# A change to a kernel

A Trainium2 kernel in Tile. Each change is traced through the code before it is run; then its result is given, and at the end why.

## The inputs

From the reference program:

~~~python
D_MODEL = 1024
BATCH = 1
SEQ = 1024
DEPTH = 2
CHUNK = 64
N_EVEN = (DEPTH + 1) // 2
N_ODD = DEPTH // 2
NORM_EPS = 1e-6
RW_WIDTH = D_MODEL // 2
RW_HEAD = 64
RW_HEADS = RW_WIDTH // RW_HEAD
RW_DECAY_LORA = 64
RW_AAA_LORA = 64
RW_GATE_LORA = 128
RW_COLS = 3 * RW_WIDTH + RW_DECAY_LORA + RW_AAA_LORA + RW_GATE_LORA
RW_LN_EPS = 64e-5
MB_WIDTH = D_MODEL // 2
MB_HEAD = 64
MB_HEADS = MB_WIDTH // MB_HEAD
MB_GROUPS = 2
MB_STATE = 128
MB_CONV = 4
MB_CONV_CH = MB_WIDTH + 2 * MB_GROUPS * MB_STATE
MB_COLS = MB_WIDTH + MB_CONV_CH + MB_HEADS
MB_NORM_EPS = 1e-5
EVEN_COLS = RW_COLS + MB_COLS
EVEN_OUT = RW_WIDTH + MB_WIDTH
ML_HEADS = 8
ML_V_WIDTH = D_MODEL
ML_QK_WIDTH = D_MODEL // 2
ML_DV = ML_V_WIDTH // ML_HEADS
ML_DQK = ML_QK_WIDTH // ML_HEADS
ML_GATE_CAP = 15.0
ODD_COLS = 2 * ML_QK_WIDTH + 2 * ML_V_WIDTH + 2 * ML_HEADS
N_MEM = 256
XA_HEADS = 4
XA_HEAD = D_MODEL // XA_HEADS
D_FF = 4 * D_MODEL
kernel_name = 'hybrid_rwkv7_mamba2_mlstm_trunk'
~~~

The reference program's inputs, by name, type and shape:

~~~text
x: float32 [1, 1024, 1024]
mem: float32 [1, 256, 1024]
norm_mix_pre: float32 [2, 1024]
norm_mix_post: float32 [2, 1024]
norm_xa_pre: float32 [2, 1024]
norm_xa_post: float32 [2, 1024]
norm_mem: float32 [2, 1024]
norm_ff_pre: float32 [2, 1024]
norm_ff_post: float32 [2, 1024]
xa_wq: float32 [2, 1024, 1024]
xa_wk: float32 [2, 1024, 1024]
xa_wv: float32 [2, 1024, 1024]
xa_wo: float32 [2, 1024, 1024]
ff_up: float32 [2, 1024, 4096]
ff_down: float32 [2, 4096, 1024]
ev_w_in: float32 [1, 1024, 3336]
ev_w_out: float32 [1, 1024, 1024]
rw_mu: float32 [1, 1792]
rw_w0: float32 [1, 512]
rw_w2: float32 [1, 64, 512]
rw_a0: float32 [1, 512]
rw_a2: float32 [1, 64, 512]
rw_g2: float32 [1, 128, 512]
rw_k_k: float32 [1, 512]
rw_k_a: float32 [1, 512]
rw_r_k: float32 [1, 8, 64]
rw_ln_w: float32 [1, 512]
rw_ln_b: float32 [1, 512]
mb_conv_w: float32 [1, 4, 1024]
mb_conv_b: float32 [1, 1024]
mb_dt_bias: float32 [1, 8]
mb_A_log: float32 [1, 8]
mb_D: float32 [1, 8]
mb_norm_w: float32 [1, 512]
ml_w_in: float32 [1, 1024, 3088]
ml_w_out: float32 [1, 1024, 1024]
ml_b_gates: float32 [1, 16]
ml_norm_w: float32 [1, 1024]
~~~

## The kernel

This version passes the check below. Parts that the changes do not touch are left out, as marked.

~~~python
import math
from contextlib import ExitStack
import numpy as np
import concourse.bass as bass
import concourse.tile as tile
from concourse import mybir
from concourse._compat import with_exitstack
F32 = mybir.dt.float32
F32R = mybir.dt.float32r
AF = mybir.ActivationFunctionType
ALU = mybir.AluOpType
P = 128
T = 1024
D = 1024
NT = T // P
NK = D // P
CH = 64
NCH = T // CH
# ... lines 19 to 27 left out
def const_table():
# ... lines 29 to 41 left out
    c[:, C_I64:C_I64 + CH] = s[:, None] == t[None, :]
# ... lines 43 to 61 stand in the diff
        self.pc = self.cp.tile([P, Q_N], F32, name="pc")
        nc.sync.dma_start(self.pc[:], A["pcols"])
        self.nh = self.cp.tile([P, 8], F32, name="nh")
        nc.gpsimd.memset(self.nh[:], -0.5)
        self.ident = self.ct[:, C_ID:C_ID + P]
        self.bones = self.ct[:, C_ONE:C_ONE + P]
    def n(self, s):
# ... lines 69 to 138 stand in the diff
        self.tick()
    def split(self, hi, lo, src):
        self.nc.scalar.activation(hi, src, AF.Copy)
        self.nc.vector.tensor_tensor(lo, src, hi.bitcast(F32), ALU.subtract)
# ... lines 143 to 163 left out
        def get(i):
            while len(got) <= min(i + ahead, len(specs) - 1):
                s = specs[len(got)]
                got.append(self.weights(**s) if isinstance(s, dict) else self.weights(s))
            w, got[i] = got[i], None
            return w
        return get
    def fm_half(self, ps, w, xt, h):
        sl = slice(512 * h, 512 * h + 512)
# ... lines 173 to 197 left out
        self.nc.scalar.activation(junk, src, AF.Square, accum_out=ss[:])
        return self.rstd(ss[:], n, NORM_EPS)
    def gain(self, row):
        g = self.ed.tile([P, D], F32, name=self.n("gain"), tag="gain", bufs=2)
# ... lines 202 to 210 left out
    def prenorm(self, x, gain, xn=None):
        if xn is None:
            xn = self.ed.tile([P, D], F32, name=self.n("xn"), tag="xn")[:]
        r = self.rms(x[:], xn)
        self.nc.vector.scalar_tensor_tensor(xn, x[:], r[:], gain[:], ALU.mult, ALU.mult)
        return xn
    def postnorm(self, ps, xsrc, xdst, gain, y=None):
        nc = self.nc
        xo = self.ed.tile([P, D], F32, name=self.n("xo"), tag="xo")
# ... lines 220 to 225 left out
        nc.sync.dma_start(xdst, xo[:])
        return xo
    def load_norm(self, src, gain, tiles, cond, free, done):
        yield cond
# ... lines 230 to 243 stand in the diff
        nc, A = self.nc, self.A
        p1, p2 = pools
        g = self.gain(A["norm_mem"][l])
        mh, ml = [p1.tile([P, NK, 256], F32R, name=self.n(s), tag=s) for s in ("mh", "ml")]
        done = [0]
        for mt in range(2):
            sl = slice(128 * mt, 128 * mt + 128)
            self.bg(self.load_norm(A["mem"][0, sl, :], g, lambda sl=sl: (mh[:, :, sl], ml[:, :, sl]), lambda: 0.0, lambda: True, done))
# ... lines 252 to 260 stand in the diff
        for i in range(2):
            ps = [self.psd() for _ in range(2)]
# ... lines 263 to 269 left out
            th, tl = [p1.tile([P, NK, 256], F32R, name=self.n(s), tag=f"{s}{i}") for s in ("th", "tl")]
            for mt in range(2):
                kv = p2.tile([P, D], F32, name=self.n("kv"), tag="kv")
                sc = 1.0 if i else 1.0 / 16
                if mt:
                    nc.scalar.activation(kv[:], ps[mt][:], AF.Copy, scale=sc)
# ... lines 276 to 282 stand in the diff
            self.until(lambda: cnt[1] >= 2 * i + 2)
            for h in range(4):
                w = [ws(16 + 8 * i + 2 * h), ws(17 + 8 * i + 2 * h)]
                for mt in range(2):
# ... lines 287 to 293 left out
                    if i:
                        o = p2.tile([P, 2, 1024], F32R, name=self.n("mo"), tag="mo")
                        self.split(o[:, 0, :], o[:, 1, :], ps[:])
                        nc.sync.dma_start(VP[2 * h + mt], o[:].bitcast(F32))
                    else:
# ... lines 299 to 311 stand in the diff
        nc.vector.scalar_tensor_tensor(out[:, 1:], ps[:, :T - 1], self.pc[:, Q_MU + col:Q_MU + col + 1], out[:, 1:], ALU.mult, ALU.add)
    def newton(self, x, y, u, eng=None):
# ... lines 314 to 318 left out
    def rw_pair(self, p, km, rm, vm, lora, wa, rm64, pool, pt, S):
        nc, pc = self.nc, self.pc
        mul, add = ALU.mult, ALU.add
# ... lines 322 to 329 stand in the diff
                ps = self.psm()
                self.mm(ps[:], wa[rows, 128 * p:128 * p + 128], lora[rows, sl])
                nc.scalar.activation(dst[:, sl], ps[:], AF.Sigmoid, bias=col(q))
        nc.scalar.activation(sq[:], km[:], AF.Square, scale=col(Q_KK))
        L = nt("xo")
        v3 = lambda x: x.rearrange("p (c t) -> p c t", t=CH)
# ... lines 336 to 342 stand in the diff
            nc.vector.tensor_scalar(sq[:, sl], ps[:], 1e-24, None, ALU.max)
        y = nt("xn")
        u = pt.tile([P, T], F32, name=self.n("u"), tag="tmp")
        nc.scalar.activation(y[:], sq[:], AF.Ln)
        nc.scalar.activation(y[:], y[:], AF.Exp, scale=-0.5)
        ar = pool.tile([P, 2, T], F32, name=self.n("ar"), tag="ar")
        eP = ar[:, 1, :]
        nc.scalar.activation(eP, L[:], AF.Exp, scale=-CDEC)
# ... lines 351 to 363 stand in the diff
        nc.gpsimd.tensor_tensor(eP, rm[:], eP, mul)
# ... lines 365 to 371 stand in the diff
        self.km_free[0] += 1
        D4 = S["FM"]
        for i, x in enumerate((bt, kt, ar[:, 0, :], vm)):
# ... lines 375 to 377 left out
        st = [pool.tile([P, NCH, 2, CH], F32, name=self.n(s), tag=s) for s in ("bk", "av")]
        for i, s in enumerate(st):
            for j in range(2):
# ... lines 381 to 387 stand in the diff
            self.mm(ps[:], rkw[:], k2[:, sl])
            nc.vector.tensor_tensor(bv[:, sl], ps[:], vm[:, sl], mul)
        self.vm_free[0] += 1
        nc.sync.dma_start(S["BV"][:, :, p, :].rearrange("w p t -> p w t"), bv[:].rearrange("p (w t) -> p w t", t=P))
# ... lines 392 to 398 stand in the diff
                    s = slice(CH * j, CH * j + CH)
                    cc = 4 * g + c
                    self.mm(pss[j][:, P * c:P * c + P], st[0][s, cc].rearrange("p a t -> p (a t)"), ar[s, :, CH * cc:CH * cc + CH])
            AB = pt.tile([P, 2, 4, P], F32, name=self.n("AB"), tag="tmp")
# ... lines 403 to 411 left out
                nc.sync.dma_start(S["TM"][i, cg, :, p, :].rearrange("c p t -> p c t"), tm[:])
# ... lines 413 to 419 stand in the diff
            for j in range(2):
                src = S["ABK"][:, CH * j:CH * j + CH, 2 * q + a, j, :]
                r0 = 64 * a + 32 * j
                for b in range(2):
# ... lines 424 to 430 stand in the diff
            if i < 8 and i % 4 == 1 or i >= 8:
                pr = pt.tile([P, B, B], F32, name=self.n("pr"), tag="tmp")
            pv = pr[:, :i, :i]
# ... lines 434 to 440 stand in the diff
                for j in range(2):
                    r0 = 64 * a + 32 * j
                    for b in range(2):
# ... lines 444 to 450 stand in the diff
        w, x = divmod(c, 2)
        cs = slice(CH * x, CH * x + CH)
        NB = 2
# ... lines 454 to 460 stand in the diff
            self.yw = pool.tile([P, 4, P], F32, name=self.n("yw"), tag="yw")
        ar, yw = self.ar, self.yw
        AB = pool.tile([P, 4, 2, P], F32, name=self.n("cAB"), tag="cAB")
        nc.sync.dma_start(AB[:], S["ABK"][c])
        BK = pool.tile([P, 4, 2, CH], F32, name=self.n("cBK"), tag="cBK")
        nc.sync.dma_start(BK[:].rearrange("p a j t -> p a (j t)"), S["TM"][0, c])
        UV = pool.tile([P, 4, 2, CH], F32, name=self.n("cUV"), tag="cUV")
        nc.sync.dma_start(UV[:].rearrange("p a j t -> p a (j t)"), S["TM"][1, c])
# ... lines 469 to 475 stand in the diff
        pv2 = q4(ps2[:, :256])
        for a, j, s, o in heads:
            self.mm(pv[s, a], AB[s, a, j, 0:CH], Tn[s, a])
        for a, j, s, o in heads:
            self.mm(pv2[s, a], AB[o, a, j, 0:CH], UV[o, a, j])
        X = nt("cX", 1)
# ... lines 482 to 494 stand in the diff
            ps = self.psm()
            pv = q4(ps[:, :256])
            for a, j, s, o in heads:
# ... lines 498 to 504 stand in the diff
            self.mm(pv[s, a], TT[s, a], R[s, a])
        nc.scalar.copy(UV[0:CH, :, 0, :], pv[0:CH])
        nc.vector.tensor_copy(UV[CH:, :, 1, :], pv[CH:])
        if S0 is not None:
            ps2 = self.psm()
            pv2 = q4(ps2[:, :256])
# ... lines 511 to 517 stand in the diff
            for a, j, s, o in heads:
                self.mm(pv[s, a], BK[:, a, j], UV[:, a, j])
            S1 = pool.tile([P, 4, CH], F32, name=self.n("S"), tag="S")
            pcb = self.PC[:, :, c].unsqueeze(2).broadcast_to([P, 4, CH])
            if S0 is None:
                nc.vector.tensor_tensor(S1[:], pv, pcb, mul)
            else:
# ... lines 525 to 531 stand in the diff
            self.mm(pv[s, a], UV[:, a, j], AB[:, a, j, CH:])
        if S0 is not None:
            nc.vector.tensor_tensor(yw[:, :, cs], yw[:, :, cs], pv, add)
        else:
# ... lines 536 to 547 stand in the diff
        nc.sync.dma_start(bv, S["BV"][w].rearrange("p a t -> p (a t)"))
        ps = self.psm()
# ... lines 550 to 556 stand in the diff
        nc.scalar.activation(y, sq, AF.Ln)
        nc.scalar.activation(y, y, AF.Exp, scale=-0.5)
        nc.vector.tensor_tensor(yc, yc, y, mul)
        nc.vector.tensor_tensor(y, y, y, mul)
        nc.vector.tensor_tensor(y, y, sq, mul)
        nc.vector.tensor_scalar(y, y, -0.5, 1.5, mul, add)
        nc.vector.tensor_tensor(yc, yc, y, mul)
        for a in range(4):
# ... lines 565 to 571 stand in the diff
        nc.vector.tensor_tensor(yc, yc, ps[:], mul)
        nc.sync.dma_start(S["YR"][w], yc)
        self.rp_done[0] += 1
    def yts(self, w):
        if w not in self.yt:
            self.yt[w] = [self.yp.tile([P, NK, P], F32R, name=self.n(s), tag=s) for s in ("yth", "ytl")]
            self.yt_n[w] = 0
# ... lines 579 to 585 stand in the diff
        col = lambda k: pc[:, Q_CW + 4 * i + k:Q_CW + 4 * i + k + 1]
# ... lines 587 to 618 left out
        ts = slice(P * t, P * t + P)
# ... lines 620 to 628 left out
    def mb_window(self, w, S, Db, pool):
        nc, ct = self.nc, self.ct
        mul, add, sub = ALU.mult, ALU.add, ALU.subtract
# ... lines 632 to 636 left out
        xbc = pool.tile([P, 8, P], F32, name=self.n("xbc"), tag="xbc", bufs=1)
# ... lines 638 to 640 left out
        aB = self.wr.tile([P, 8, P], F32, name=self.n("aB"), tag="wr")
        ad = S["AD"][0, :, ws]
# ... lines 643 to 649 stand in the diff
        aT = self.sm.tile([P, 2, 8], F32, name=self.n("aT"), tag="aT")
# ... lines 651 to 662 left out
        Bt = pool.tile([P, 2, P], F32, name=self.n("Bt"), tag="Bt", bufs=1)
# ... lines 664 to 667 left out
        G = self.wr.tile([P, 8, P], F32, name=self.n("G"), tag="wr")
# ... lines 669 to 675 left out
        nc.scalar.activation(ea[:, 0, :], aT[:, 0, :], AF.Exp)
        nc.vector.tensor_tensor(ea[:, 1, :], aB[:, :, P - 1], aT[:, 0, :], sub)
        nc.scalar.activation(ea[:, 1, :], ea[:, 1, :], AF.Exp)
# ... lines 679 to 685 stand in the diff
            for g in range(2):
                c = slice(256 * g, 256 * g + 256)
                self.mm(ps[:, c], Bt[:, g, :], xde[:, c])
# ... lines 689 to 712 left out
        for g in range(2):
            c = slice(256 * g, 256 * g + 256)
            nc.scalar.activation(jk[:, c], y[:, c], AF.Square, accum_out=ss[:, g:g + 1])
        r = self.rstd(ss[:], 256, MB_EPS, 2)
# ... lines 717 to 726 stand in the diff
        yt = self.yts(w)
        self.split(yt[0][:, 4:8, :], yt[1][:, 4:8, :], ps[:].rearrange("p (k t) -> p k t", t=P))
        self.split(yt[0][:, 0:4, :], yt[1][:, 0:4, :], yr[:].rearrange("p (k t) -> p k t", t=P))
# ... lines 730 to 732 left out
        ts = slice(P * w, P * w + P)
        yt = self.yt.pop(w)
# ... lines 735 to 741 left out
    def mixer0(self, xt, near, sides, prev, x_in, x_out, cond):
        nc, A, pc = self.nc, self.A, self.pc
        S = {"FM": self.scratch([4, P, 4, T]), "AR": self.scratch([NT, P, 4, 2, P]), "BV": self.scratch([NT, P, 4, P]),
             "ABK": self.scratch([NCH, P, 4, 2, P]), "TM": self.scratch([2, NCH, P, 4, P]), "T": self.scratch([2, NCH, P, 4, CH]),
# ... lines 746 to 754 stand in the diff
        pt = self.pool(near, "tmp", 2, sides[0])
# ... lines 756 to 761 left out
        sgd = pq.tile([P, T], F32, name="sgd")
# ... lines 763 to 782 left out
        lora = p1.tile([P, T], F32, name="lora")
# ... lines 784 to 795 left out
            g2 = p.tile([P, 512], F32, name="g2", bufs=1)
# ... lines 797 to 838 left out
    def mix_end(self, l, near, far, sides, pw, src, scales, x_in, x_out):
        wo = self.w8(pw)
        n = [0]
        def load():
# ... lines 843 to 856 stand in the diff
    def ml_gates(self, ps, pool, S):
        nc, pc = self.nc, self.pc
        mul, add, sub = ALU.mult, ALU.add, ALU.subtract
        nt = lambda s, n=8: pool.tile([n, T], F32, name=self.n(s), tag=s, bufs=1)
        gs = nt("gs", 40)
        bg = self.sm.tile([40, 1], F32, name=self.n("bg"), tag="bg")
# ... lines 863 to 875 left out
        rm = nt("rm")
# ... lines 877 to 900 left out
    def ml_window(self, w, S, pool):
        nc, ct = self.nc, self.ct
        mul, add = ALU.mult, ALU.add
        ws = slice(P * w, P * w + P)
        yield lambda: 0.0 if self.mw_done[0] >= w - 1 else None
        qk = pool.tile([P, 2, 4, P], F32, name=self.n("qk"), tag="qk")
        nc.sync.dma_start(qk[:], S["QK"][w])
        v1 = pool.tile([P, 8, P + 1], F32, name=self.n("v1"), tag="v1")
        nc.gpsimd.memset(v1[:, :, P:P + 1], 1.0)
        nc.sync.dma_start(v1[:, :, 0:P], S["V"][w].rearrange("p (h v) -> p h v", h=8))
        G = pool.tile([P, 8, P], F32, name=self.n("G"), tag="G")
        ap = S["G"][0, :, ws]
        nc.sync.dma_start(G[:], bass.AP(ap.tensor, ap.offset, [[0, P], [T, 8], [1, P]]))
        sib = pool.tile([P, 4, P], F32, name=self.n("sib"), tag="sib")
        for j in range(2):
            ap = S["G"][1, j:8, ws]
# ... lines 917 to 924 stand in the diff
# ... lines 925 to 931 left out
        qs = pool.tile([P, 4, P], F32, name=self.n("qs"), tag="qs", bufs=1)
# ... lines 933 to 936 left out
        for a in range(4):
            self.tr(ps[:, P * a:P * a + P], qk[:, 1, a, :])
# ... lines 939 to 945 stand in the diff
            self.mm(pss[h % 2][:, P * i:P * i + P], qk[hs(h), 1, i, :], qk[hs(h), 0, i, :])
        for g, ps in enumerate(pss):
            gv = G[:, g:8:2, :]
# ... lines 949 to 951 left out
        if w < NT - 1:
            C1 = pool.tile([P, 4, P + 1], F32, name=self.n("C"), tag="C")
            for g0, gn in ((0, 2), (2, 2)):
# ... lines 955 to 962 left out
                else:
                    for i in range(gn):
# ... lines 965 to 972 stand in the diff
# ... lines 973 to 989 left out
        for h in range(8):
            nc.scalar.activation(G[:, h, :], y[:, h, :], AF.Square, accum_out=ss[:, h:h + 1])
# ... lines 992 to 999 stand in the diff
        self.mw_done[0] += 1
    def mixer1(self, xt, near, sides, prev, x_in, x_out, cond):
        nc, A, pc = self.nc, self.A, self.pc
# ... lines 1003 to 1009 stand in the diff
        def gates(raw):
            rv = raw[:].rearrange("p (k c) -> p k c", c=P)
            nc.sync.dma_start(rv[:, :, 0:8], A["ml_g"][:, :, 0:8])
# ... lines 1013 to 1055 left out
        done, hl = [0], []
# ... lines 1057 to 1068 left out
    def xattn(self, l, near, sides, pw, xa, x_in, x_out, KP, VP):
        nc, A = self.nc, self.A
        pq, done, hl, used = xa
# ... lines 1072 to 1078 left out
        def pt(t):
# ... lines 1080 to 1091 stand in the diff
            pss = [self.psd() for t in ts]
            for k in range(NK):
                for t, ps in zip(ts, pss):
                    for hh in range(2):
                        sl = slice(512 * hh, 512 * hh + 512)
# ... lines 1097 to 1099 left out
        for t in range(NT):
# ... lines 1101 to 1112 left out
            pr.append(self.wr.tile([P, 1024], F32, name=self.n("p"), tag="wr") if t < 2 else p1.tile([P, 1024], F32, name=self.n("p"), tag=f"p{t}"))
            for h4 in range(4):
                c = slice(256 * h4, 256 * h4 + 256)
                nc.scalar.activation(pr[t][:, c], ps[:, c], AF.Exp, bias=mx[:, h4:h4 + 1], accum_out=sm[:, h4:h4 + 1])
            rs = self.sm.tile([P, 4], F32, name=self.n("rs"), tag="rs")
# ... lines 1118 to 1124 stand in the diff
        g_post = self.gain(A["norm_xa_post"][l])
        g_ff = self.gain(A["norm_ff_pre"][l])
        fin = [0]
# ... lines 1128 to 1134 stand in the diff
                sl = slice(512 * hh, 512 * hh + 512)
                for k in range(NK):
                    self.mm3(ps[:, sl], (h[:, k, :], lo[:, k, :]), (vp[k][0][:, sl], vp[k][1][:, sl]), k == 0, k == NK - 1)
            if t + 2 < NT:
# ... lines 1139 to 1145 stand in the diff
    def mlp(self, l, xt, qx, side, x_in, x_out, cond, l_next=None):
        nc, A = self.nc, self.A
        NC = 16
        KC = 4096 // NC // P
        ca, ctx = ExitStack(), ExitStack()
# ... lines 1151 to 1160 left out
        fin = [0]
# ... lines 1162 to 1179 left out
        def add(ps, t, h, c):
            sl = slice(512 * h, 512 * h + 512)
            if c == 0:
                nc.vector.tensor_copy(acc[:, t, sl], ps[:])
            else:
                nc.vector.tensor_tensor(acc[:, t, sl], ps[:], acc[:, t, sl], ALU.add)
        def finish(t):
            ts = slice(P * t, P * t + P)
            yield lambda: 0.0 if l_next is None or fin[0] >= t - 1 else None
# ... lines 1189 to 1195 stand in the diff
            wd = wds(c)
            nxt = up(c + 1)
            for t in range(NT):
# ... lines 1199 to 1206 left out
        xt_next = g_next = None
# ... lines 1208 to 1210 left out
        th = [(t, h) for t in range(NT) for h in range(2)]
# ... lines 1212 to 1228 left out
        return xt_next, lambda n=NT: fin[0] >= n, ca
    def run(self, out):
        A, nc = self.A, self.nc
        KP = [self.scratch([NK, P, 2, 1024]) for _ in range(2)]
        VP = [self.scratch([NK, P, 2, 1024]) for _ in range(2)]
        xs = [A["x"][0]] + [self.scratch([T, D]) for _ in range(5)] + [out[0]]
        near = ExitStack()
        xt = self.xtp(self.pool(near, "xt", 1, "left"))
        with ExitStack() as ctx:
            self.wb = self.pool(ctx, "wb", 4, "right")
            pools = self.pool(ctx, "mp", 1, "right"), self.pool(ctx, "mq", 2, "right")
            g = self.gain(A["norm_mix_pre"][0])
            done = [0]
            for l in range(2):
                self.memside(l, KP[l], VP[l], pools)
                if l == 0:
                    for t in range(NT):
                        ts = slice(P * t, P * t + P)
                        self.bg(self.load_norm(A["x"][0, ts, :], g, lambda ts=ts: (xt[0][:, :, ts], xt[1][:, :, ts]),
                                               lambda t=t: 0.0 if done[0] > t - 2 else None, lambda: True, done))
            self.drain()
        cond = lambda n=NT: done[0] >= n
        prev = ExitStack()
        for l in range(2):
            sides = ("left", "right")[::1 - 2 * l]
            near, pw, xa = (self.mixer0, self.mixer1)[l](xt, near, sides, prev, xs[3 * l], xs[3 * l + 1], cond)
            xt, qx, far, cond = self.xattn(l, near, sides, pw, xa, xs[3 * l + 1], xs[3 * l + 2], KP[l], VP[l])
            xt, cond, prev = self.mlp(l, xt, qx, sides[0], xs[3 * l + 2], xs[3 * l + 3], cond, 1 if l == 0 else None)
            near = far
        prev.close()
        near.close()
# ... lines 1260 to 1305 left out
~~~

## The check

Each version is built for the chip and then run in the instruction-level simulator with its race detector on. The run must end, and the outputs must be finite and agree with the reference within bounds. A version can fail by a data race, a semaphore race, a deadlock, NaN or inf, wrong values, a read of memory that it has not written, or a refusal by the build. The simulator fills memory that was never written with NaN and refuses most reads of bytes that still belong to an earlier tile. Tile gives a tile its slot at its first write; tiles of one tag take their slots in the order in which the code first writes them, while other ready work may be reordered; a deadlock over slots is found when the kernel is built.

## Change 1, to the kernel above

~~~diff
--- before.py
+++ after.py
@@ -43,19 +43,140 @@
     return c
 def row_bcast(ap, n, parts=P):
     return bass.AP(ap.tensor, ap.offset, [[0, parts], [1, n]])
+class Plan:
+    def __init__(self):
+        self.t = dict.fromkeys(("pe", "act", "dve", "pool", "sync", "swq"), 0.0)
+        self.writes, self.reads, self.base = {}, {}, {}
+        self.psum, self.dram = set(), set()
+        self.table = None
+    def span(self, ap):
+        dims = list(ap.ap)
+        lo = ap.offset
+        if ap.tensor.name not in self.dram:
+            lo %= max(dims[0][0], 1)
+            dims = dims[1:]
+        dims = [(st, c) for st, c in dims if c > 1 and st > 0]
+        hi = lo + sum(st * (c - 1) for st, c in dims) + 1
+        dims.sort(reverse=True)
+        run = 1
+        while dims and dims[-1][0] <= run:
+            st, c = dims.pop()
+            run = max(run, st * (c - 1) + run)
+        starts = [lo]
+        for st, c in dims:
+            if len(starts) * c > 64:
+                return lo, hi, None
+            starts = [x + st * i for x in starts for i in range(c)]
+        return lo, hi, (starts, run)
+    @staticmethod
+    def meet(a, b):
+        if a[0] >= b[1] or b[0] >= a[1]:
+            return False
+        if a[2] is None or b[2] is None:
+            return True
+        return any(x < y + b[2][1] and y < x + a[2][1] for x in a[2][0] for y in b[2][0])
+    def ready(self, ap):
+        w = self.writes.get(ap.tensor.name)
+        if not w:
+            return 0.0
+        m = self.span(ap)
+        return max([t for s, t in w if self.meet(s, m)], default=0.0)
+    def wrote(self, ap, t):
+        m = self.span(ap)
+        w = self.writes.setdefault(ap.tensor.name, [])
+        w[:] = [e for e in w if not (m[0] <= e[0][0] and e[0][1] <= m[1] and e[1] <= t and (m[2] is None or len(m[2][0]) == 1))][-40:]
+        w.append((m, t))
+    def last(self, name):
+        return max([self.reads.get(name, 0.0), self.base.get(name, 0.0)] + [t for _, t in self.writes.get(name, ())])
+    def run(self, key, price, ins, outs, lat=0.1):
+        t = self.t[key]
+        for x in ins:
+            t = max(t, self.ready(x) + 0.05)
+        for x in outs:
+            n = x.tensor.name
+            t = max(t, self.base.get(n, 0.0))
+            if key != "pe":
+                t = max(t, self.reads.get(n, 0.0) if n not in self.dram else 0.0)
+        t += price
+        self.t[key] = t
+        for x in ins:
+            n = x.tensor.name
+            self.reads[n] = max(self.reads.get(n, 0.0), t)
+        for x in outs:
+            self.wrote(x, t + lat)
+    def call(self, key, op, a, k):
+        aps = [x for x in a if isinstance(x, bass.AP)]
+        outs = [k["out"]] if "out" in k else [aps.pop(0)]
+        if k.get("accum_out") is not None:
+            outs.append(k["accum_out"])
+        ins = aps + [x for q, x in k.items() if isinstance(x, bass.AP) and q not in ("out", "accum_out")]
+        size = lambda x: math.prod(c for _, c in x.ap[1:])
+        n = max(size(x) for x in ins[:2] + outs[:1])
+        if op == "dma_start":
+            x = outs[0] if outs[0].tensor.name in self.dram else ins[0]
+            full = math.prod(c for _, c in x.ap)
+            occ = full * 4 / 3.4e5 * (1.0 if x.ap[-1][0] == 1 and x.ap[-1][1] >= 128 else 2.0)
+            return self.run("swq" if key == "pool" else "sync", occ, ins, outs, 2.0)
+        if key == "dve":
+            wide = sum(size(x) > 1 for x in ins) > 1 or op in ("tensor_reduce", "tensor_tensor_scan") or any(x.tensor.name in self.psum for x in ins)
+            price = 0.065 + n / (960 if wide else 1900)
+        elif key == "act":
+            price = 0.05 + n * 0.0009
+            f = a[2] if len(a) > 2 else None
+            g = "e" if f in (AF.Exp, AF.Ln) else "s" if f == AF.Sigmoid else "t" if f == AF.Tanh else None
+            if g is not None and g != self.table:
+                self.table, price = g, price + 1.3
+        else:
+            price = 0.05 + n * (0.0022 if op == "tensor_tensor" else 0.0009)
+        self.run(key, price, ins, outs)
+class Engine:
+    def __init__(self, plan, key, eng):
+        self.plan, self.key, self.eng = plan, key, eng
+    def __getattr__(self, op):
+        f = getattr(self.eng, op)
+        def call(*a, **k):
+            r = f(*a, **k)
+            self.plan.call(self.key, op, a, k)
+            return r
+        return call
+class Core:
+    def __init__(self, plan, nc):
+        self.tensor = nc.tensor
+        self.vector, self.scalar, self.gpsimd, self.sync = (
+            Engine(plan, q, e) for q, e in (("dve", nc.vector), ("act", nc.scalar), ("pool", nc.gpsimd), ("sync", nc.sync)))
+class Pool:
+    def __init__(self, plan, pool, bufs):
+        self.plan, self.pool, self.bufs, self.live = plan, pool, bufs, {}
+    def tile(self, shape, dt, name, tag=None, bufs=None):
+        k = {} if tag is None else {"tag": tag}
+        if bufs is not None:
+            k["bufs"] = bufs
+        t = self.pool.tile(shape, dt, name=name, **k)
+        n = t[:].tensor.name
+        v = self.live.setdefault(tag or name, [])
+        if len(v) >= (bufs or self.bufs):
+            v.sort(key=self.plan.last)
+            self.plan.base[n] = self.plan.last(v.pop(0))
+        v.append(n)
+        return t
+    def free(self, tag, bufs=None):
+        v = self.live.get(tag, ())
+        return 0.0 if len(v) < (bufs or self.bufs) else min(map(self.plan.last, v))
 class Trunk:
     def __init__(self, ctx, tc, A):
-        self.ctx, self.tc, self.nc, self.A = ctx, tc, tc.nc, A
+        self.plan = Plan()
+        self.clock = self.plan.t
+        self.ctx, self.tc, self.nc, self.A = ctx, tc, Core(self.plan, tc.nc), A
         nc = self.nc
         self.uid = 0
-        self.pt = 0.0
         self.streams = []
+        self.plan.dram.update(x.tensor.name for x in A.values())
         self.cp = self.pool(ctx, "const")
         self.sm = self.pool(ctx, "small", 4)
         self.ed = self.pool(ctx, "edge", 2)
         self.wr = self.pool(ctx, "wr", 2)
-        self.pd = ctx.enter_context(tc.tile_pool(name="pd", bufs=2, space=bass.MemoryType.PSUM))
-        self.pm = ctx.enter_context(tc.tile_pool(name="pm", bufs=4, space=bass.MemoryType.PSUM))
+        self.pd = Pool(self.plan, ctx.enter_context(tc.tile_pool(name="pd", bufs=2, space=bass.MemoryType.PSUM)), 2)
+        self.pm = Pool(self.plan, ctx.enter_context(tc.tile_pool(name="pm", bufs=4, space=bass.MemoryType.PSUM)), 4)
         self.dram = ctx.enter_context(tc.tile_pool(name="scratch", bufs=1, space=bass.MemoryType.DRAM))
         self.ct = self.cp.tile([P, C_N], F32, name="ct")
         nc.sync.dma_start(self.ct[:], A["consts"])
@@ -69,70 +190,79 @@
         self.uid += 1
         return f"{s}_{self.uid}"
     def pool(self, ctx, name, bufs=1, side=None):
-        return ctx.enter_context(self.tc.tile_pool(name=self.n(name), bufs=bufs, reuse_waits="tile", side=side))
+        return Pool(self.plan, ctx.enter_context(self.tc.tile_pool(name=self.n(name), bufs=bufs, reuse_waits="tile", side=side)), bufs)
     def scratch(self, shape, dt=F32):
         nm = self.n("scr")
-        return self.dram.tile(shape, dt, name=nm, tag=nm)
+        t = self.dram.tile(shape, dt, name=nm, tag=nm)
+        self.plan.dram.add(t[:].tensor.name)
+        return t
     def xtp(self, pool):
         return [pool.tile([P, NK, T], F32R, name=self.n(s), tag=s) for s in ("xth", "xtl")]
     def w8(self, pool):
         t = [pool.tile([P, 2, 1024], F32R, name=self.n("w8"), tag=f"w{k}") for k in range(NK)]
         return [(x[:, 0, :], x[:, 1, :]) for x in t]
     def psd(self):
-        return self.pd.tile([P, 1024], F32, name=self.n("pd"), tag="pd")
+        t = self.pd.tile([P, 1024], F32, name=self.n("pd"), tag="pd")
+        self.plan.psum.add(t[:].tensor.name)
+        return t
     def psm(self):
-        return self.pm.tile([P, 512], F32, name=self.n("pm"), tag="pm")
-    def bg(self, gen, lat=0.0, first=False):
-        s = [self.pt + lat, gen, self.pt]
+        t = self.pm.tile([P, 512], F32, name=self.n("pm"), tag="pm")
+        self.plan.psum.add(t[:].tensor.name)
+        return t
+    def bg(self, gen, first=False):
+        s = [lambda: 0.0, gen, self.clock["pe"]]
         if first:
             self.streams.insert(0, s)
         else:
             self.streams.append(s)
+    def ready(self, *tiles):
+        return max(self.plan.ready(x if isinstance(x, bass.AP) else x[:]) for x in tiles)
+    def idle(self, eng, lead):
+        return lambda: self.clock[eng] - lead
     def _ready(self, s):
-        r = s[0]() if callable(s[0]) else s[0]
-        return None if r is None else max(r, s[2])
+        r = s[0]()
+        return None if r is None else max(r, s[2], self.pm.free("pm"))
     def _step(self, s):
         try:
             y = next(s[1])
-            s[0] = y if callable(y) else self.pt + y
-            s[2] = self.pt
+            s[0] = y if callable(y) else lambda y=y: self.ready(*y)
+            s[2] = self.clock["pe"]
         except StopIteration:
             self.streams.remove(s)
+    def _best(self):
+        best = None
+        for s in self.streams:
+            r = self._ready(s)
+            if r is not None and (best is None or r < best[0]):
+                best = (r, s)
+        return best
     def tick(self):
-        again = True
-        while again:
-            again = False
-            for s in self.streams:
-                r = self._ready(s)
-                if r is not None and r <= self.pt:
-                    self._step(s)
-                    again = True
-                    break
+        self.fill(0.0)
+    def fill(self, t):
+        while True:
+            b = self._best()
+            if b is None or b[0] > max(t, self.clock["pe"]):
+                break
+            self._step(b[1])
     def until(self, cond):
         while not cond():
-            best = None
-            for s in self.streams:
-                r = self._ready(s)
-                if r is not None and (best is None or r < best[0]):
-                    best = (r, s)
-            assert best is not None, "streams wait for each other"
-            self.pt = max(self.pt, best[0])
-            self._step(best[1])
+            b = self._best()
+            assert b is not None, "streams wait for each other"
+            self._step(b[1])
     def drain(self):
         self.until(lambda: not self.streams)
     def mm(self, out, lhsT, rhs, start=True, stop=True):
-        n = 1
-        for _, c in rhs.ap[1:]:
-            n *= c
-        if lhsT.dtype == F32R:
-            self.pt += max(0.1225, n / 2400 + 0.003)
-        else:
-            self.pt += max(0.1, 4 * n / 2400 + 0.02)
+        n = math.prod(c for _, c in rhs.ap[1:])
+        price = max(0.1225, n / 2400 + 0.003) if lhsT.dtype == F32R else max(0.08, 4 * n / 2400 + 0.01)
+        self.plan.run("pe", price, (lhsT, rhs), (out,), 0.2)
         self.nc.tensor.matmul(out, lhsT=lhsT, rhs=rhs, start=start, stop=stop)
     def tr(self, out, in_, ident=None):
-        self.pt += 0.1225
+        self.plan.run("pe", 0.1225, (in_,), (out,), 0.2)
         self.nc.tensor.transpose(out, in_, self.ident if ident is None else ident)
     def mm3(self, out, a, b, start, stop):
+        need = max(self.ready(*a, *b), self.plan.base.get(out.tensor.name, 0.0))
+        if need > self.clock["pe"]:
+            self.fill(need)
         self.mm(out, a[0], b[0], start, False)
         self.mm(out, a[0], b[1], False, False)
         self.mm(out, a[1], b[0], False, stop)
@@ -230,14 +360,13 @@
         x = self.ed.tile([P, D], F32, name=self.n("x"), tag="xo")
         self.nc.sync.dma_start(x[:], src)
         xn = self.prenorm(x, gain)
-        yield 6.5
-        yield lambda: 0.0 if free() else None
+        yield lambda: self.ready(xn) if free() else None
         hi, lo = tiles()
         self.transpose_split(xn, hi, lo)
         done[0] += 1
-    def tail_norm(self, xo, gain, hi, lo, done, lat=5.0, xn=None):
-        xn = self.prenorm(xo, gain, xn)
-        yield lat
+    def tail_norm(self, xo, gain, hi, lo, done):
+        xn = self.prenorm(xo, gain)
+        yield (xn,)
         self.transpose_split(xn, hi, lo)
         done[0] += 1
     def memside(self, l, KP, VP, pools):
@@ -252,9 +381,8 @@
         ws = self.wstream([A[w][l, 128 * k:128 * k + 128, :] for w in ("xa_wk", "xa_wv", "xa_wqT", "xa_wo") for k in range(NK)], 2)
         ths = []
         def turn(kv, hi, lo, cnt):
+            yield (kv,)
             self.transpose_split(kv, hi, lo)
-            cnt[0] += 1
-            yield 2.0
             cnt[1] += 1
         cnt = [0, 0]
         self.until(lambda: done[0] == 2)
@@ -276,7 +404,7 @@
                 else:
                     nc.vector.tensor_scalar(kv[:], ps[mt][:], sc, None, ALU.mult)
                 sl = slice(128 * mt, 128 * mt + 128)
-                self.bg(turn(kv, th[:, :, sl], tl[:, :, sl], cnt), 3.0 + mt)
+                self.bg(turn(kv, th[:, :, sl], tl[:, :, sl], cnt))
             ths.append((th, tl))
         for i in range(2):
             th, tl = ths[i]
@@ -299,13 +427,13 @@
                         kv = p2.tile([P, D], F32, name=self.n("kv"), tag="kv")
                         nc.scalar.copy(kv[:], ps[:])
                         def store(kv, c0):
+                            yield (kv,)
                             o = p2.tile([P, 2, 1024], F32R, name=self.n("mo"), tag="mo")
                             ov = o[:].rearrange("p a (k m) -> p a k m", m=128)
                             self.transpose_split(kv, ov[:, 0], ov[:, 1])
                             for a in range(2):
                                 nc.sync.dma_start(KP[:, :, a, c0:c0 + 128].rearrange("k p m -> p k m"), ov[:, a].bitcast(F32))
-                            yield 0.0
-                        self.bg(store(kv, 256 * h + 128 * mt), 2.0)
+                        self.bg(store(kv, 256 * h + 128 * mt))
     def mix_tile(self, ps, col, out):
         nc = self.nc
         nc.scalar.activation(out, ps[:], AF.Copy, scale=self.omu[:, col:col + 1])
@@ -322,8 +450,7 @@
         col = lambda q: pc[:, q + p:q + p + 1]
         nt = lambda s: self.ed.tile([P, T], F32, name=self.n(s), tag=s)
         H = (slice(0, 512), slice(512, 1024))
-        yield lambda: 0.0 if self.rw_done[0] >= p else None
-        yield 1.5
+        yield lambda: self.ready(lora, km, rm, vm) if self.rw_done[0] >= p else None
         sg, a, sq = nt("xo"), nt("gain"), nt("xn")
         for rows, dst, q in ((slice(0, 64), sg, Q_W0), (slice(64, 128), a, Q_A0)):
             for sl in H:
@@ -336,7 +463,7 @@
         nc.vector.tensor_tensor_scan(L[:], rm64[:], sg[:], 0.0, mul, add)
         rkw = self.sm.tile([P, P], F32, name=self.n("rkw"), tag="rkw", bufs=1)
         nc.gpsimd.tensor_scalar(rkw[:], self.bones, col(Q_RK), None, mul)
-        yield 2.0
+        yield (sq, rkw)
         for sl in H:
             ps = self.psm()
             self.mm(ps[:], self.bones, sq[:, sl])
@@ -351,13 +478,13 @@
         eN = nt("gain")
         nc.scalar.activation(eN[:], L[:], AF.Exp, scale=CDEC)
         self.newton(sq[:], y[:], u[:])
-        yield 4.0
+        yield self.idle("dve", 1.0)
         kn = nt("xo")
         nc.vector.scalar_tensor_tensor(kn[:], km[:], col(Q_KK), y[:], mul, mul)
         bt = nt("xn")
         nc.vector.tensor_tensor(bt[:], kn[:], a[:], mul)
         nc.vector.tensor_tensor(bt[:], bt[:], eN[:], mul)
-        yield 3.5
+        yield self.idle("dve", 1.0)
         nc.vector.scalar_tensor_tensor(v3(ar[:, 0, :])[:, :, 1:], v3(kn[:])[:, :, 1:], -1.0, v3(eP)[:, :, 0:CH - 1], mul, mul)
         nc.gpsimd.tensor_scalar(v3(ar[:, 0, :])[:, :, 0], v3(kn[:])[:, :, 0], -1.0, None, mul)
         nc.gpsimd.tensor_copy(self.PC[:, p, :], v3(eP)[:, :, CH - 1])
@@ -365,7 +492,7 @@
         k2 = nt("xn")
         nc.scalar.activation(k2[:], a[:], AF.Identity, scale=col(Q_KA), bias=self.oka[:, p:p + 1])
         nc.vector.tensor_tensor(k2[:], k2[:], km[:], mul)
-        yield 3.5
+        yield self.idle("dve", 1.0)
         kt = nt("xo")
         nc.vector.tensor_tensor(kt[:], k2[:], eN[:], mul)
         nc.gpsimd.tensor_tensor(k2[:], k2[:], rm[:], mul)
@@ -381,7 +508,7 @@
                 rows = slice(CH * j, CH * j + CH)
                 for x in range(2):
                     nc.sync.dma_start(s[rows, :, x ^ j, :], D4[p, rows, 2 * i + x, :].rearrange("p (c t) -> p c t", t=CH))
-        yield 10.0
+        yield (*st, k2)
         bv = nt("xn")
         for sl in H:
             ps = self.psm()
@@ -392,7 +519,7 @@
         muv = self.ct[:, C_MU:C_MU + P].unsqueeze(1).broadcast_to([P, 4, P])
         for g in range(4):
             cg = slice(4 * g, 4 * g + 4)
-            yield 0.5
+            yield lambda: max(pt.free("tmp"), pool.free("tm0"), pool.free("tm1"))
             pss = [self.psm() for _ in range(2)]
             for c in range(4):
                 for j in range(2):
@@ -413,7 +540,7 @@
         self.rw_done[0] += 1
     def rw_inverse(self, q, pool, pt, S):
         nc = self.nc
-        yield lambda: 0.0 if self.rw_done[0] >= 2 * q + 2 else None
+        yield lambda: 0.0 if self.rw_done[0] >= 2 * q + 2 and self.inv_done[0] == q else None
         B = 32
         As = pool.tile([P, B, B], F32, name=self.n("As"), tag="As")
         for a in range(2):
@@ -424,7 +551,7 @@
                     v = src[:, B * b:B * b + B, B * b:B * b + B]
                     nc.sync.dma_start(As[r0 + 16 * b:r0 + 16 * b + 16], v)
         Ts = pool.tile([P, B, B], F32, name=self.n("Ts"), tag="Ts")
-        yield 6.0
+        yield (As,)
         nc.gpsimd.memset(Ts[:], 0.0)
         nc.gpsimd.memset(Ts[:].rearrange("p i k -> p (i k)")[:, 0:B * B:B + 1], 1.0)
         for i in range(1, B):
@@ -434,7 +561,7 @@
             nc.vector.tensor_tensor(pv, Ts[:, :i, :i].rearrange("p k j -> p j k"), As[:, :i, i].unsqueeze(1).broadcast_to([P, i, i]), ALU.mult)
             nc.vector.tensor_reduce(Ts[:, i, :i], pv, mybir.AxisListType.X, ALU.add)
             if i >= 7 or i % 4 == 0:
-                yield 0.5 + 0.004 * i * i
+                yield self.idle("dve", 0.4)
         nc.vector.tensor_copy(As[:], Ts[:].rearrange("p i k -> p k i"))
         for n_, x in enumerate((Ts, As)):
             for a in range(2):
@@ -444,7 +571,6 @@
                         dst = S["T"][n_, :, CH * j + B * b:CH * j + B * b + B, 2 * q + a, B * b:B * b + B]
                         nc.sync.dma_start(dst, x[r0 + 16 * b:r0 + 16 * b + 16])
         self.inv_done[0] += 1
-        self.inv_t = self.pt + 5.0
     def rw_chunk(self, c, S, pool, sgd, g2):
         nc, ct = self.nc, self.ct
         mul, add = ALU.mult, ALU.add
@@ -454,7 +580,7 @@
         q4 = lambda v: v.rearrange("p (a t) -> p a t", a=4)
         nt = lambda s, b=None: pool.tile([P, 4, CH], F32, name=self.n(s), tag=s, bufs=b)
         heads = [(a, j, slice(CH * j, CH * j + CH), slice(CH - CH * j, 2 * CH - CH * j)) for a in range(4) for j in range(2)]
-        yield lambda: self.inv_t if self.inv_done[0] == 2 and self.ck_done[0] >= c + 1 - NB and self.rp_done[0] >= w - 1 else None
+        yield lambda: 0.0 if self.inv_done[0] == 2 and self.ck_done[0] >= c + 1 - NB and self.rp_done[0] >= w - 1 else None
         if x == 0:
             self.ar = pool.tile([P, 4, 2, P], F32, name=self.n("car"), tag="car")
             nc.sync.dma_start(self.ar[:], S["AR"][w])
@@ -469,7 +595,7 @@
         Tn, TT = nt("cT"), nt("cTT")
         nc.sync.dma_start(Tn[:], S["T"][0, c])
         nc.sync.dma_start(TT[:], S["T"][1, c])
-        yield 4.5
+        yield (AB, BK, UV, Tn, TT)
         ps = self.psm()
         pv = q4(ps[:, :256])
         ps2 = self.psm()
@@ -482,13 +608,13 @@
         nc.vector.tensor_tensor(X[:], pv, ct[:, C_LEV + 4 * CH:C_LEV + 5 * CH].unsqueeze(1).broadcast_to([P, 4, CH]), mul)
         akv = nt("akv")
         nc.scalar.copy(akv[:], pv2)
-        yield 1.0
+        yield (X,)
         ps = self.psm()
         pv = q4(ps[:, :256])
         for a, j, s, o in heads:
             self.mm(pv[s, a], X[s, a], TT[s, a])
         nc.vector.tensor_tensor(TT[:], pv, TT[:], add)
-        yield lambda: self.S_t if self.S_c == c else None
+        yield lambda: None if self.S_c != c else self.ready(TT) if self.S0 is None else self.ready(TT, self.S0)
         S0 = self.S0
         R = akv
         if S0 is not None:
@@ -498,7 +624,7 @@
                 self.mm(pv[s, a], ar[s, a, 0, cs], S0[s, a])
             R = nt("cR")
             nc.vector.tensor_tensor(R[:], pv, akv[:], add)
-            yield 0.8
+            yield (R,)
         ps = self.psm()
         pv = q4(ps[:, :256])
         for a, j, s, o in heads:
@@ -511,7 +637,7 @@
             for a, j, s, o in heads:
                 self.mm(pv2[s, a], S0[s, a], ar[s, a, 1, cs])
             nc.scalar.copy(yw[:, :, cs], pv2)
-        yield 0.8
+        yield (UV,)
         if c < NCH - 1:
             ps = self.psm()
             pv = q4(ps[:, :256])
@@ -525,7 +651,7 @@
                 tmp = nt("Stmp", 1)
                 nc.vector.tensor_tensor(tmp[:], pv, S0[:], add)
                 nc.vector.tensor_tensor(S1[:], tmp[:], pcb, mul)
-            self.S0, self.S_c, self.S_t = S1, c + 1, self.pt + 1.2
+            self.S0, self.S_c = S1, c + 1
         ps = self.psm()
         pv = q4(ps[:, :256])
         for a, j, s, o in heads:
@@ -536,12 +662,12 @@
             nc.scalar.copy(yw[:, :, cs], pv)
         self.ck_done[0] += 1
         if x == 1:
-            self.bg(self.rw_post(w, yw, S, pool, sgd, g2), 1.0)
+            self.bg(self.rw_post(w, yw, S, pool, sgd, g2))
     def rw_post(self, w, yw, S, pool, sgd, g2):
         nc, pc = self.nc, self.pc
         mul, add = ALU.mult, ALU.add
         f = lambda x: x.rearrange("p a t -> p (a t)")
-        yield lambda: 0.0 if self.rp_done[0] >= w else None
+        yield lambda: self.ready(yw) if self.rp_done[0] >= w else None
         t1 = self.ed.tile([P, 2, 512], F32, name=self.n("pt"), tag="xo")
         t2 = self.ed.tile([P, 2, 512], F32, name=self.n("pt"), tag="xn")
         yc, bv, sq, y = t1[:, 0, :], t1[:, 1, :], t2[:, 0, :], t2[:, 1, :]
@@ -550,7 +676,7 @@
         self.mm(ps[:], self.bones, f(yw[:]))
         nc.vector.scalar_tensor_tensor(yc, ps[:], -1.0 / CH, f(yw[:]), mul, add)
         nc.scalar.activation(sq, yc, AF.Square)
-        yield 2.0
+        yield (sq,)
         ps = self.psm()
         self.mm(ps[:], self.bones, sq)
         nc.vector.tensor_scalar(sq, ps[:], 1.0 / CH, RW_LN_EPS, mul, add)
@@ -565,7 +691,7 @@
             c = slice(128 * a, 128 * a + 128)
             nc.vector.tensor_scalar(yc[:, c], yc[:, c], pc[:, Q_LW + a:Q_LW + a + 1], pc[:, Q_LB + a:Q_LB + a + 1], mul, add)
         nc.gpsimd.tensor_tensor(yc, yc, bv, add)
-        yield 6.0
+        yield (yc,)
         ps = self.psm()
         for a in range(4):
             self.mm(ps[:, 128 * a:128 * a + 128], g2[:, 128 * a:128 * a + 128], sgd[:, 128 * w:128 * w + 128])
@@ -579,7 +705,6 @@
         return self.yt[w]
     def yt_part(self, w):
         self.yt_n[w] += 1
-        self.yt_t[w] = self.pt + 1.5
     def mb_conv(self, i, ps, pool, S):
         nc, pc = self.nc, self.pc
         e = pool.tile([P, T], F32, name=self.n("ce"), tag="cv")
@@ -643,7 +768,7 @@
         nc.sync.dma_start(aB[:], bass.AP(ad.tensor, ad.offset, [[0, P], [T, 8], [1, P]]))
         a8 = pool.tile([8, 2, P], F32, name=self.n("a8"), tag="a8", bufs=1)
         nc.sync.dma_start(a8[:], S["AD"][:, :, ws].rearrange("a h t -> h a t"))
-        yield 4.5
+        yield (xbc, aB, a8)
         ps = self.psm()
         for i in range(2):
             self.tr(ps[:, 8 * i:8 * i + 8], a8[:, i, :], self.ident[0:8, 0:8])
@@ -679,7 +804,7 @@
         nc.scalar.activation(ea[:, 2, :], aB[:, :, P - 1], AF.Exp)
         xde = nt("xde")
         nc.gpsimd.tensor_tensor(h8(xde[:]), h8(xdt[:]), b64(ea[:, 1, :]), mul)
-        yield 6.0
+        yield (G, xde, Bt)
         M0 = self.M0
         if w < NT - 1:
             ps = self.psm()
@@ -717,10 +842,10 @@
         for g in range(2):
             c = slice(256 * g, 256 * g + 256)
             nc.vector.tensor_scalar(y[:, c], y[:, c], r[:, g:g + 1], None, mul)
-        yield 7.0
         yield lambda: 0.0 if self.op_done[0] >= w - 1 and self.rp_done[0] > w else None
         yr = pool.tile([P, 512], F32, name=self.n("yr"), tag="yr", bufs=1)
         nc.sync.dma_start(yr[:], S["YR"][w])
+        yield (y, yr)
         ps = self.psm()
         for i in range(4):
             self.tr(ps[:, 128 * i:128 * i + 128], y[:, 128 * i:128 * i + 128])
@@ -746,9 +871,9 @@
              "YR": self.scratch([NT, P, 512]), "XBC": self.scratch([NT, P, 8, P]), "Z": self.scratch([NT, P, 512]), "AD": self.scratch([2, 8, T])}
         self.S0 = self.M0 = None
         self.km_free, self.vm_free, self.mw_s = [0], [0], [0]
-        self.S_c, self.S_t, self.inv_t = 0, 0.0, 0.0
+        self.S_c = 0
         self.rw_done, self.inv_done, self.ck_done, self.mw_done = [0], [0], [0], [0]
-        self.yt, self.yt_n, self.yt_t = {}, {}, {}
+        self.yt, self.yt_n = {}, {}
         self.rp_done, self.op_done = [0], [0]
         far = ExitStack()
         self.wb = self.pool(near, "wb", 3, sides[0])
@@ -843,14 +968,13 @@
             for k in range(NK):
                 self.weights(src[0, P * k:P * k + P, :], scale=scales[k], into=wo[k])
                 n[0] += 1
-                yield 1.2
+                yield self.idle("dve", 1.5)
         self.bg(load(), first=True)
         g = self.gain(self.A["norm_mix_post"][l])
         xa = self.xa_begin(l, near, sides, x_out)
         self.until(lambda: n[0] == NK)
         for w in range(NT):
             self.until(lambda: self.yt_n.get(w) == 1)
-            self.pt = max(self.pt, self.yt_t[w])
             self.outproj(w, wo, x_in, x_out, g)
         far.close()
         return near, pw, xa
@@ -917,8 +1041,7 @@
             nc.sync.dma_start(sib[CH * j:CH * j + CH], bass.AP(ap.tensor, ap.offset, [[0, CH], [2 * T, 4], [1, P]]))
         g3 = pool.tile([8, 3, P], F32, name=self.n("g3"), tag="g3")
         nc.sync.dma_start(g3[:], S["G"][2:5, :, ws].rearrange("a h t -> h a t"))
-        yield 5.0
-        yield lambda: 0.0 if self.mw_y[0] >= w else None
+        yield lambda: self.ready(qk, v1, G, sib, g3) if self.mw_y[0] >= w else None
         ps = self.psm()
         for i in range(3):
             self.tr(ps[:, 8 * i:8 * i + 8], g3[:, i, :], self.ident[0:8, 0:8])
@@ -939,7 +1062,7 @@
         kw = pool.tile([P, 8, CH], F32, name=self.n("kw"), tag="kw", bufs=1)
         if w < NT - 1:
             nc.vector.tensor_tensor(kw[:], ps[:].rearrange("p (h c) -> p h c", h=8), gT[:, 1, :].unsqueeze(2).broadcast_to([P, 8, CH]), mul)
-        yield 5.5
+        yield (G, kw if w < NT - 1 else G, qs if w > 0 else G)
         pss = [self.psm() for _ in range(2)]
         for h in range(8):
             i = h // 2
@@ -965,8 +1088,7 @@
                         a = g0 + i
                         nc.vector.scalar_tensor_tensor(C1[:, a, :], C0[:, a, :], sib[:, a, P - 1:P], pv[:, i, :], mul, add)
             self.C0, self.C_w = C1, w + 1
-        yield 0.5
-        yield lambda: 0.0 if self.mw_done[0] >= w and self.o_done[0] > w else None
+        yield lambda: self.ready(G) if self.mw_done[0] >= w and self.o_done[0] > w else None
         y = self.ed.tile([P, 8, P], F32, name=self.n("ly"), tag="xn")
         so = self.ed.tile([P, 8, P], F32, name=self.n("so"), tag="xo")
         nc.sync.dma_start(so[:].rearrange("p h v -> p (h v)"), S["O"][w])
@@ -992,8 +1114,7 @@
         r = self.rstd(ss[:], P, NORM_EPS, 8)
         for h in range(8):
             nc.vector.scalar_tensor_tensor(y[:, h, :], y[:, h, :], r[:, h:h + 1], so[:, h, :], mul, mul)
-        yield 12.0
-        yield lambda: 0.0 if self.op_done[0] >= w - 1 else None
+        yield lambda: self.ready(y) if self.op_done[0] >= w - 1 else None
         yt = self.yts(w)
         self.transpose_split(y[:].rearrange("p h v -> p (h v)"), yt[0], yt[1])
         self.yt_part(w)
@@ -1003,7 +1124,7 @@
         S = {"QK": self.scratch([NT, P, 2, 4, P]), "V": self.scratch([NT, P, D]), "O": self.scratch([NT, P, D]), "G": self.scratch([5, 8, T])}
         self.C0, self.C_w = None, 0
         self.mw_done, self.mw_y, self.o_done = [0], [0], [0]
-        self.yt, self.yt_n, self.yt_t = {}, {}, {}
+        self.yt, self.yt_n = {}, {}
         self.rp_done, self.op_done = [0], [0]
         far = ExitStack()
         self.wb = self.pool(near, "wb", 6, sides[0])
@@ -1080,12 +1201,11 @@
             h = [pq.tile([P, NK, 128], F32R, name=self.n(s), tag=s) for s in ("sh", "sl")]
             hl.append(h)
             def gen():
-                yield lambda: p_t[t] if t in p_t else None
+                yield lambda: self.ready(pr[t]) if len(pr) > t and t in p_t else None
                 self.transpose_split(pr[t], h[0], h[1])
                 pdone[0] += 1
-                p_r[t] = self.pt + 1.5
             self.bg(gen())
-        p_t, p_r, pdone, pr = {}, {}, [0], []
+        p_t, pdone, pr = set(), [0], []
         vp = None
         def scores(ts):
             self.until(lambda: done[0] > ts[-1])
@@ -1118,7 +1238,7 @@
             nc.vector.reciprocal(rs[:], sm[:])
             pv = pr[t][:].rearrange("p (h m) -> p h m", m=256)
             nc.gpsimd.tensor_tensor(pv, pv, rs[:].unsqueeze(2).broadcast_to([P, 4, 256]), ALU.mult)
-            p_t[t] = self.pt + 6.0
+            p_t.add(t)
         kc.close()
         qx = self.pool(far, "xt", 1, sides[1])
         xt = self.xtp(qx)
@@ -1128,7 +1248,6 @@
         for t in range(NT):
             ts = slice(128 * t, 128 * t + 128)
             self.until(lambda: pdone[0] > t)
-            self.pt = max(self.pt, p_r[t])
             h, lo = hl[NT + t]
             ps = self.psd()
             for hh in range(2):
@@ -1139,7 +1258,7 @@
                 pt(t + 2)
             self.until(lambda: fin[0] >= t - 1)
             xo = self.postnorm(ps[:], x_in[ts, :], x_out[ts, :], g_post)
-            self.bg(self.tail_norm(xo, g_ff, xt[0][:, :, ts], xt[1][:, :, ts], fin, 9.0))
+            self.bg(self.tail_norm(xo, g_ff, xt[0][:, :, ts], xt[1][:, :, ts], fin))
         self.until(lambda: fin[0] >= 4)
         near.close()
         return xt, qx, far, lambda n=NT: fin[0] >= n
@@ -1189,7 +1308,7 @@
             y = self.wr.tile([P, T], F32, name=self.n("yn"), tag="wr")
             xo = self.postnorm(acc[:, t, :], x_in[ts, :], x_out[ts, :], g_post, y[:])
             if l_next is not None:
-                yield from self.tail_norm(xo, g_next, xt_next[0][:, :, ts], xt_next[1][:, :, ts], fin, 9.0)
+                yield from self.tail_norm(xo, g_next, xt_next[0][:, :, ts], xt_next[1][:, :, ts], fin)
         wds = lambda c: [ws(2 * KC * c + KC + j) for j in range(KC)]
         us = up(0)
         for c in range(NC - 2):
~~~

### Trace

1. Hunks in the diff's order.
 - `Plan`, `Engine`, `Core`, `Pool`: host-side bookkeeping around the engines and pools.
 - `__init__`, `pool`, `scratch`, `psd`, `psm`: pools are wrapped, names recorded. Shapes, tags and bufs stay.
 - `bg`, `_ready`, `_step`, `_best`, `fill`, `until`, `mm`, `tr`, `mm3`: stream choice uses modelled times, plus `self.pm.free("pm")`.
 - `load_norm`, `tail_norm`, `turn`, `store`: yields name tiles; `cnt[0] += 1` and the `xn`/`lat` parameters go.
 - `rw_pair`, `rw_inverse`, `rw_chunk`, `rw_post`: numeric delays become readiness. `rw_inverse` gains `self.inv_done[0] == q`.
 - `mb_window`: `yield (y, yr)` moves behind the `yr` DMA.
 - `mix_end`, `ml_window`, `xattn`, `mlp`: `yt_t` and `p_r` go; `p_t` becomes a set.

2. Does the wrapper alter any instruction? `Engine.__getattr__` calls `r = f(*a, **k)` with unchanged arguments, then books a price and returns `r`. `Core.tensor` is the raw engine. `Pool.tile` forwards shape, dtype, name, tag and bufs only when given; an absent tag stays absent. Every wait is still generated by Tile from the same operands. No semaphore or raw access is added, so the change can act only through the order of emission.

3. Can the bookkeeping itself raise? For `memset(self.nh[:], -0.5)`: `aps` has one entry, it is popped as output, `ins` is empty, and `ins[:2] + outs[:1]` still has one element. For a DMA load, `outs[0]` is SBUF and `ins[0]` is the DRAM operand. For `activation(junk, src, AF.Square, accum_out=...)`, `a[2]` is the function and `accum_out` joins the outputs. `span` on an SBUF operand takes `lo %= max(dims[0][0], 1)`, never zero; broadcasts of step 0 are filtered by `st > 0`. `ready` has `default=0.0`. `last` always has two entries in its list. `out` may be missing from `dram`, which would alter only a price.

4. Are the new yields of the right kind? `_step` accepts a callable or unpacks a tuple. `yield (kv,)`, `yield (*st, k2)`, `yield (y, yr)` and `yield (xn,)` are tuples. `idle` returns a lambda. `ready` takes an AP as it is and slices a tile; `xn` from `prenorm` is an AP, `kv` a tile. Every numeric yield in the printed lines is replaced. `free` is called on `pt` and `pool`, which come from `self.pool`; the tags `tm0` and `tm1` are in left-out lines, and an unknown tag gives `()` and returns 0.0. Whether left-out lines read `cnt[0]` or pass `xn=` cannot be seen.

5. Could `fill` re-enter a running generator? It is called in `mm3` before the first matmul, and `mm3` already ended in `self.tick()`. The printed streams call `mm`, `tr` and `transpose_split`. A stream calling `mm3` would already have hit the same nested scan. `fill` stops when `b[0] > max(t, pe)`; each step either ends a stream or moves it on, so the loop is finite. A stream run before a main tile's first write uses `psm`, while the main projection loops shown use `psd`.

6. Data gates. `rw_chunk` once waited for `self.inv_t`; now it waits for `inv_done[0] == 2`. The T DMAs are emitted before `self.inv_done[0] += 1`, and the load `Tn` comes after, so Tile sees write then read on S["T"]. The chain gate `self.S_c != c` still returns None until `S1` has been written, and only then reads `self.S0`. For c = 0, `S0` is None and `ready(TT)` is used. For c = 15 no `S1` is made. In `xattn`, `ready(pr[t]) if len(pr) > t and t in p_t` reads `pr[t]` only after its normalisation, because `p_t.add(t)` follows the gpsimd multiply. `turn` raises `cnt[1]` after its transposes are emitted, so `until(cnt[1] >= 2 * i + 2)` still precedes the readers of `th`.

7. Do slots deadlock? The risk is tag `xn` of `ed`, two slots. A third holder must not have its PSUM tile first written ahead of the transposes that free both slots. The hardest place printed is `memside(1)`: streams x_0 to x_7 come earlier in the list than mem streams m0 and m1. `pm.free` adds one common value, which can create ties that go to the list's first stream.
 First trips: after the `yield cond` steps, x_0 and x_1 emit `prenorm`, then m0 and m1, whose gate is 0.0. The order of `xn` is x0, x1, m0, m1. x_0 transposes; `done > 0` admits x_2, whose `prenorm` is booked on DVE behind x_0's splits. x_1 transposes. Now `pm.free` is the last read of x_0's first PSUM tile, earlier on DVE than x_2's `prenorm`. So `ready(x_2)` is the larger, and m0 goes before x_2.

8. Next trip: after m0, `pm.free` may exceed both `ready(m1)` and `ready(x_2)`. The tie goes to x_2. x_2's `xn` needs the slot of m0, already released in the code; m1 keeps the other. x_3 then takes x_2's slot, and so on to x_7, with m1 late but never needed by them. x streams keep list order equal to emission order. When no x stream remains, m1 runs and `until(done[0] == 2)` ends. No cycle forms.

9. Other `xn` users. `rw_pair` is serial by `rw_done[0] >= p`; `sq`, `y`, `bt`, `k2` keep their order. `rw_post` is serial by `rp_done[0] >= w` and shares with the `postnorm` of `outproj`. In `xattn`, a tail's transposes wait only for its own `xn`, and one projection of eight k steps of `mm3` likely gives time to run a tail. In `ml_window`, `mw_done[0] >= w` keeps one `y` alive. `finish` is bounded by `fin[0] >= t - 1`.

10. Remaining tags. `rw_inverse` at i = 7 yields with `pr` alive, but i = 8 takes a new one and the old is not read again, so `tmp` cannot be held against `rw_pair`. Its new gate makes q = 0 then q = 1 serial: q = 0 passes at `rw_done` 2, q = 1 at 4 with `inv_done` 1. `yr` has one buffer, now held over a yield; a later window's `yr` waits for the earlier split, whose `ps` needs only `y`. `load()` yields `idle`, which `until` can always choose, so `n[0] == NK` is reached.

11. Numbers are unaffected: accumulation flags and arithmetic order inside each tile are those of before. PSUM tiles of `pm` are still filled and evacuated within one step in the printed streams, so no tile is held over a yield.

12. Weighing: no data or semaphore fault should come from re-ordered emission under Tile so long as each read is still emitted behind its own write, as step 6 traces for the data gates. The leading danger is a slot cycle at build, then a leftover in unseen lines. The riskiest new point is the tie made by `self.pm.free("pm")` with `xn` held by mem streams; it is closed by x_2's `prenorm` being booked after x_0's splits through `done[0] > t - 2`. The forecast is a pass, with deadlock as the main alternative.

Verdict before the run: it passes the check (chance of passing: 70 in 100).

### Result

The version passed the check.

## Why change 1 passed

A near version deadlocked:

~~~text
DeadlockException: Deadlock detected!
Tile Ts_752_4454 (needed by I-4520, InstMemset from kernel.py::138) is waiting for a slot of tag 'Ts' of pool 'r2_405' (bufs=1); all of that tag's slots are held by Ts_577_3316.
Tile As_751_4445 (needed by I-4446, InstDMACopy from kernel.py::138) is waiting for a slot of tag 'As' of pool 'r2_405' (bufs=1); all of that tag's slots are held by As_576_3307.
Tile pt_1050_5836 (needed by I-5838, InstDMACopy from kernel.py::138) is waiting for a slot of tag 'xo' of pool 'edge_3' (bufs=2); all of that tag's slots are held by pt_920_5225, pt_955_5396.
[cut]
~~~

From that version to this one:

~~~diff
--- before.py
+++ after.py
@@ -541,5 +541,5 @@
     def rw_inverse(self, q, pool, pt, S):
         nc = self.nc
-        yield lambda: 0.0 if self.rw_done[0] >= 2 * q + 2 else None
+        yield lambda: 0.0 if self.rw_done[0] >= 2 * q + 2 and self.inv_done[0] == q else None
         B = 32
         As = pool.tile([P, B, B], F32, name=self.n("As"), tag="As")
~~~

Likely the easiest place to break is `rw_inverse`. Its tiles `As` and `Ts` are held across many yields, while the near version's message gives their tags `bufs=1`. The generator writes `As` and `Ts`, then yields `self.idle("dve", 0.4)` at i = 4, 7, 8 and on to 31, and reads both again after each.

Without `self.inv_done[0] == q`, the q = 1 stream needs only `rw_done[0] >= 4`. Its gate then returns 0.0, whereas the half-finished q = 0 stream returns `self.clock["dve"] - 0.4`. `_best` takes the smaller value (each raised by its last-step time and `pm.free`), so q = 1 can write its tiles first.

The message shows this pair: `Ts_752_4454` waits for `Ts_577_3316`, and `As_751_4445` for `As_576_3307`. The older tiles still have work that the code emits later. The rest of the cycle is cut; likely that work stands behind newer tiles, and the `xo` waiter `pt_1050_5836` is in the same jam.

The added clause admits q = 1 only after `self.inv_done[0] += 1`, which follows q = 0's last reads. In the earlier kernel the fixed delays `0.5 + 0.004 * i * i` likely finished q = 0 in time (not run). The rule is in the code: a one-buffer tile held over yields, whose remaining work can stand behind the newer stream's tiles, is made safe by running its streams in series.

On a chip. No chip run of this version is shown, and a pass in the simulator leaves that open.

The trace in hindsight. The forecast was right. Step 10 decided it: the new gate makes q = 0 and q = 1 serial. It did not say that `As` and `Ts` are held over yields, or that q = 1 could otherwise win `_best`.

Step 12, "The riskiest new point is the tie made by `self.pm.free("pm")`", is false: the near run, which has that tie, jams at `As`, `Ts` and `xo`, and one gate clause cures it.

Step 6, "once waited for `self.inv_t`; now it waits for `inv_done[0] == 2`", is false: the old gate tested both.

Steps 7 and 8 guessed modelled times, and step 9's "gives time to run a tail" is a guess. Step 4 left unseen readers of `cnt[0]` and callers passing `xn=` open; the pass settles those and the slot doubts for the build.

To carry over. When fixed delays between generator streams become readiness estimates, list each tile with one buffer that is held across a yield, and, where its remaining work can stand behind the newer stream's tiles, check that a gate keeps a second instance of the same stream from writing that tag before the first has emitted its last read.
